# Prompt mixing phase: attention heads start earlier, the chunk outer products split into separate steps, norm squares issued sooner, and mixer weight loads moved behind the first projection pair

A Trainium2 kernel in raw Bass, reviewed for correctness before it was run.

## The reference

~~~python
import math
import jax
import jax.numpy as jnp
from jax import lax
import numpy as np
D_MODEL = 1024
BATCH = 1
SEQ = 1024
DEPTH = 1
DEC_BATCH = 8
DEC_SEQ = 16
PAST_LEN = 256
CHUNK = 64
N_META = 16
Q_BLOCK = 128
RWKV_HEAD_DIM = 64
RWKV_WIDTH = D_MODEL // 2
RWKV_HEADS = RWKV_WIDTH // RWKV_HEAD_DIM
DECAY_LORA = 64
AAA_LORA = 64
GATE_LORA = 128
DECAY_SCALE = 0.6065306597126334
V_HEAD = 64
MLA_WIDTH = D_MODEL - RWKV_WIDTH
MLA_HEADS = MLA_WIDTH // V_HEAD
Q_LORA = 384
KV_LORA = 256
QK_NOPE = 64
QK_ROPE = 32
ATTN_SCALE = (QK_NOPE + QK_ROPE) ** -0.5
ROPE_THETA = 10000.0
MIX_WIDTH = RWKV_WIDTH + MLA_WIDTH
C_RWKV = 3 * RWKV_WIDTH + DECAY_LORA + AAA_LORA + GATE_LORA
C_MLA = Q_LORA + KV_LORA + QK_ROPE
C_IN = C_RWKV + C_MLA
D_FF = 4 * D_MODEL
LN_EPS = 1e-5
RMS_EPS = 1e-6
GN_EPS = 64e-5
DEEPNORM_ALPHA = (2.0 * DEPTH) ** 0.25
DEEPNORM_BETA = (8.0 * DEPTH) ** -0.25
NEG_INF = -1e30
kernel_name = 'hymba_rwkv7_mla_streaming_encoder_step'
def _layernorm(x, g, b):
    xf = x.astype(jnp.float32)
    mu = jnp.mean(xf, -1, keepdims=True)
    var = jnp.mean(jnp.square(xf - mu), -1, keepdims=True)
    return ((xf - mu) * lax.rsqrt(var + LN_EPS) * g + b).astype(x.dtype)
def _rmsnorm(x, g):
    xf = x.astype(jnp.float32)
    return (xf * lax.rsqrt(jnp.mean(xf * xf, -1, keepdims=True) + RMS_EPS) * g).astype(x.dtype)
def _rope_tables(pos):
    inv = ROPE_THETA ** (-jnp.arange(0, QK_ROPE, 2, dtype=jnp.float32) / QK_ROPE)
    ang = pos.astype(jnp.float32)[:, None] * inv[None, :]
    return jnp.cos(ang), jnp.sin(ang)
def _rope(x, cos, sin):
    half = QK_ROPE // 2
    x1, x2 = x[..., :half], x[..., half:]
    return jnp.concatenate([x1 * cos - x2 * sin, x1 * sin + x2 * cos], axis=-1).astype(x.dtype)
def _project(xn, shift_prev, w_in, mu_shift):
    p = jnp.einsum('bld,dc->blc', xn, w_in)
    pr, pm = p[..., :C_RWKV], p[..., C_RWKV:]
    prev = jnp.concatenate([shift_prev.astype(pr.dtype), pr[:, :-1]], axis=1)
    return pr + mu_shift * (prev - pr), pm, pr[:, -1:]
def _rwkv7(pr_s, s0, w_decay_up, decay_base, w_aaa_up, aaa_base, w_gate_up, k_k, k_a, r_k, gn_g, gn_b):
    f32 = jnp.float32
    p = pr_s.astype(f32)
    b, l, _ = p.shape
    W = RWKV_WIDTH
    o_ad = 3 * W + DECAY_LORA
    o_gd = o_ad + AAA_LORA
    r, k, v = p[..., :W], p[..., W:2 * W], p[..., 2 * W:3 * W]
    wd, ad, gd = p[..., 3 * W:o_ad], p[..., o_ad:o_gd], p[..., o_gd:]
    w = jnp.exp(-DECAY_SCALE * jax.nn.sigmoid(decay_base + jnp.tanh(wd) @ w_decay_up))
    a = jax.nn.sigmoid(aaa_base + ad @ w_aaa_up)
    g = jax.nn.sigmoid(gd) @ w_gate_up
    heads = lambda t: t.reshape(b, l, RWKV_HEADS, RWKV_HEAD_DIM)
    kk = heads(k * k_k)
    kk = kk / jnp.maximum(jnp.sqrt(jnp.sum(kk * kk, -1, keepdims=True)), 1e-12)
    kt = k * (1.0 + (a - 1.0) * k_a)
    tm = lambda t: jnp.moveaxis(t, 1, 0)
    xs = (tm(heads(r)), tm(heads(w)), tm(heads(kt)), tm(heads(v)), tm(kk), tm(heads(a)))
    def step(S, inp):
        r_t, w_t, k_t, v_t, kk_t, a_t = inp
        sa = jnp.einsum('bhij,bhj->bhi', S, -kk_t)
        S = S * w_t[..., None, :] + sa[..., :, None] * (kk_t * a_t)[..., None, :] + v_t[..., :, None] * k_t[..., None, :]
        return S, jnp.einsum('bhij,bhj->bhi', S, r_t)
    S, ys = lax.scan(step, s0.astype(f32), xs)
    y = jnp.moveaxis(ys, 0, 1)
    mu = jnp.mean(y, -1, keepdims=True)
    var = jnp.mean(jnp.square(y - mu), -1, keepdims=True)
    yn = ((y - mu) * lax.rsqrt(var + GN_EPS)).reshape(b, l, W) * gn_g + gn_b
    bonus = (jnp.sum(heads(r * kt * r_k), -1, keepdims=True) * heads(v)).reshape(b, l, W)
    return ((yn + bonus) * g).astype(pr_s.dtype), S
def _mla_q(pm, q_norm_g, w_qb, cos, sin):
    b, l, _ = pm.shape
    q = jnp.einsum('blr,rc->blc', _rmsnorm(pm[..., :Q_LORA], q_norm_g), w_qb)
    q = q.reshape(b, l, MLA_HEADS, QK_NOPE + QK_ROPE)
    return q[..., :QK_NOPE], _rope(q[..., QK_NOPE:], cos[None, :, None], sin[None, :, None])
def _mla_latent(pm, kv_norm_g, cos, sin):
    c = _rmsnorm(pm[..., Q_LORA:Q_LORA + KV_LORA], kv_norm_g)
    kr = _rope(pm[..., Q_LORA + KV_LORA:], cos[None], sin[None])
    return c, kr
def _mla_expand(c, w_kvb):
    b, l, _ = c.shape
    kv = jnp.einsum('blr,rc->blc', c, w_kvb).reshape(b, l, MLA_HEADS, QK_NOPE + V_HEAD)
    return kv[..., :QK_NOPE], kv[..., QK_NOPE:]
def _mla_attend(q_nope, q_rope, k_nope, k_rope, v, mask):
    s = jnp.einsum('bqhd,bkhd->bhqk', q_nope, k_nope) + jnp.einsum('bqhr,bkr->bhqk', q_rope, k_rope)
    s = s.astype(jnp.float32) * ATTN_SCALE
    if mask is not None:
        s = jnp.where(mask, s, NEG_INF)
    p = jax.nn.softmax(s, axis=-1).astype(v.dtype)
    return jnp.einsum('bhqk,bkhd->bqhd', p, v)
def _mla_prompt_attention(qn, qr, kn, kr, v, cid):
    b, l = qn.shape[0], qn.shape[1]
    seq = l - N_META
    meta_o = _mla_attend(qn[:, :N_META], qr[:, :N_META], kn[:, :N_META], kr[:, :N_META], v[:, :N_META], None)
    n_blk = seq // Q_BLOCK
    blocks = lambda t: jnp.moveaxis(t[:, N_META:].reshape((b, n_blk, Q_BLOCK) + t.shape[2:]), 1, 0)
    cq = cid[N_META:].reshape(n_blk, Q_BLOCK)
    def one_block(args):
        qn_i, qr_i, cq_i = args
        mask = cid[None, :] <= cq_i[:, None]
        return _mla_attend(qn_i, qr_i, kn, kr, v, mask)
    o = lax.map(one_block, (blocks(qn), blocks(qr), cq))
    o = jnp.moveaxis(o, 0, 1).reshape(b, seq, MLA_HEADS, V_HEAD)
    return jnp.concatenate([meta_o, o], axis=1)
def _merge(o_rw, o_at, mla_out_g, w_out):
    b, l = o_rw.shape[0], o_rw.shape[1]
    o_at = _rmsnorm(o_at.reshape(b, l, MLA_WIDTH), mla_out_g).astype(o_rw.dtype)
    return jnp.einsum('blc,cd->bld', jnp.concatenate([o_rw, o_at], axis=-1), w_out)
def _post(x, mix, ln1_g, ln1_b, w_up, w_down, ln2_g, ln2_b):
    h = _layernorm(DEEPNORM_ALPHA * x + mix, ln1_g, ln1_b)
    f = jnp.einsum('blf,fd->bld', jnp.square(jax.nn.relu(jnp.einsum('bld,df->blf', h, w_up))), w_down)
    return _layernorm(DEEPNORM_ALPHA * h + f, ln2_g, ln2_b)
def setup_inputs(seed: int = 0) -> dict:
    key = jax.random.key(seed)
    keys = jax.random.split(key, 40)
    def nrm(i, shape, scale=1.0):
        return scale * jax.random.normal(keys[i], shape, jnp.float32)
    Dp = DEPTH
    return {
        'x_prompt': nrm(0, (BATCH, SEQ, D_MODEL)),
        'x_sample': nrm(1, (DEC_BATCH, DEC_SEQ, D_MODEL)),
        'cache_mla_latent': nrm(2, (Dp, DEC_BATCH, PAST_LEN, KV_LORA)),
        'cache_mla_rope': nrm(3, (Dp, DEC_BATCH, PAST_LEN, QK_ROPE)),
        'state_rwkv': nrm(4, (Dp, DEC_BATCH, RWKV_HEADS, RWKV_HEAD_DIM, RWKV_HEAD_DIM), 0.1),
        'state_shift': nrm(5, (Dp, DEC_BATCH, 1, C_RWKV)),
        'meta_tokens': nrm(6, (N_META, D_MODEL)),
        'ln_in_g': 1.0 + nrm(7, (D_MODEL,), 0.05),
        'ln_in_b': nrm(8, (D_MODEL,), 0.02),
        'w_in': nrm(9, (Dp, D_MODEL, C_IN), D_MODEL ** -0.5),
        'mu_shift': jax.random.uniform(keys[10], (Dp, C_RWKV), jnp.float32),
        'w_decay_up': nrm(11, (Dp, DECAY_LORA, RWKV_WIDTH), DECAY_LORA ** -0.5),
        'decay_base': nrm(12, (Dp, RWKV_WIDTH), 0.5),
        'w_aaa_up': nrm(13, (Dp, AAA_LORA, RWKV_WIDTH), AAA_LORA ** -0.5),
        'aaa_base': nrm(14, (Dp, RWKV_WIDTH), 0.5),
        'w_gate_up': nrm(15, (Dp, GATE_LORA, RWKV_WIDTH), GATE_LORA ** -0.5),
        'k_k': 0.85 + nrm(16, (Dp, RWKV_WIDTH), 0.1),
        'k_a': 1.0 + nrm(17, (Dp, RWKV_WIDTH), 0.1),
        'r_k': nrm(18, (Dp, RWKV_WIDTH), 0.1),
        'gn_g': 1.0 + nrm(19, (Dp, RWKV_WIDTH), 0.05),
        'gn_b': nrm(20, (Dp, RWKV_WIDTH), 0.02),
        'q_norm_g': 1.0 + nrm(21, (Dp, Q_LORA), 0.05),
        'w_qb': nrm(22, (Dp, Q_LORA, MLA_HEADS * (QK_NOPE + QK_ROPE)), Q_LORA ** -0.5),
        'kv_norm_g': 1.0 + nrm(23, (Dp, KV_LORA), 0.05),
        'w_kvb': nrm(24, (Dp, KV_LORA, MLA_HEADS * (QK_NOPE + V_HEAD)), KV_LORA ** -0.5),
        'mla_out_g': 1.0 + nrm(25, (Dp, MLA_WIDTH), 0.05),
        'w_out': nrm(26, (Dp, MIX_WIDTH, D_MODEL), DEEPNORM_BETA * MIX_WIDTH ** -0.5),
        'ln1_g': 1.0 + nrm(27, (Dp, D_MODEL), 0.05),
        'ln1_b': nrm(28, (Dp, D_MODEL), 0.02),
        'w_up': nrm(29, (Dp, D_MODEL, D_FF), D_MODEL ** -0.5),
        'w_down': nrm(30, (Dp, D_FF, D_MODEL), DEEPNORM_BETA * D_FF ** -0.5),
        'ln2_g': 1.0 + nrm(31, (Dp, D_MODEL), 0.05),
        'ln2_b': nrm(32, (Dp, D_MODEL), 0.02),
    }
def reference(x_prompt, x_sample, cache_mla_latent, cache_mla_rope, state_rwkv, state_shift,
              meta_tokens, ln_in_g, ln_in_b, w_in, mu_shift, w_decay_up, decay_base, w_aaa_up,
              aaa_base, w_gate_up, k_k, k_a, r_k, gn_g, gn_b, q_norm_g, w_qb, kv_norm_g, w_kvb,
              mla_out_g, w_out, ln1_g, ln1_b, w_up, w_down, ln2_g, ln2_b):
    b_p, seq = x_prompt.shape[0], x_prompt.shape[1]
    b_s, dec_seq = x_sample.shape[0], x_sample.shape[1]
    meta = jnp.broadcast_to(meta_tokens.astype(x_prompt.dtype)[None], (b_p, N_META, D_MODEL))
    hp = _layernorm(jnp.concatenate([meta, x_prompt], axis=1), ln_in_g, ln_in_b)
    hs = _layernorm(x_sample, ln_in_g, ln_in_b)
    cos_p, sin_p = _rope_tables(jnp.arange(N_META + seq))
    cos_s, sin_s = _rope_tables(PAST_LEN + jnp.arange(dec_seq))
    cid_p = jnp.concatenate([jnp.full((N_META,), -1, jnp.int32), jnp.arange(seq, dtype=jnp.int32) // CHUNK])
    lat_p, rope_p, wkv_p, shift_p = [], [], [], []
    lat_s, rope_s, wkv_s, shift_s = [], [], [], []
    for l in range(DEPTH):
        rw = (w_decay_up[l], decay_base[l], w_aaa_up[l], aaa_base[l], w_gate_up[l],
              k_k[l], k_a[l], r_k[l], gn_g[l], gn_b[l])
        post = (ln1_g[l], ln1_b[l], w_up[l], w_down[l], ln2_g[l], ln2_b[l])
        pr, pm, last = _project(hp, jnp.zeros((b_p, 1, C_RWKV), hp.dtype), w_in[l], mu_shift[l])
        o_rw, s_fin = _rwkv7(pr, jnp.zeros((b_p, RWKV_HEADS, RWKV_HEAD_DIM, RWKV_HEAD_DIM), jnp.float32), *rw)
        qn, qr = _mla_q(pm, q_norm_g[l], w_qb[l], cos_p, sin_p)
        c_p, kr_p = _mla_latent(pm, kv_norm_g[l], cos_p, sin_p)
        kn, vv = _mla_expand(c_p, w_kvb[l])
        o_at = _mla_prompt_attention(qn, qr, kn, kr_p, vv, cid_p)
        hp = _post(hp, _merge(o_rw, o_at, mla_out_g[l], w_out[l]), *post)
        lat_p.append(c_p)
        rope_p.append(kr_p)
        wkv_p.append(s_fin.astype(x_prompt.dtype))
        shift_p.append(last)
        pr, pm, last = _project(hs, state_shift[l], w_in[l], mu_shift[l])
        o_rw, s_fin = _rwkv7(pr, state_rwkv[l], *rw)
        qn, qr = _mla_q(pm, q_norm_g[l], w_qb[l], cos_s, sin_s)
        c_s, kr_s = _mla_latent(pm, kv_norm_g[l], cos_s, sin_s)
        c_all = jnp.concatenate([cache_mla_latent[l].astype(c_s.dtype), c_s], axis=1)
        kr_all = jnp.concatenate([cache_mla_rope[l].astype(kr_s.dtype), kr_s], axis=1)
        kn, vv = _mla_expand(c_all, w_kvb[l])
        o_at = _mla_attend(qn, qr, kn, kr_all, vv, None)
        hs = _post(hs, _merge(o_rw, o_at, mla_out_g[l], w_out[l]), *post)
        lat_s.append(c_s)
        rope_s.append(kr_s)
        wkv_s.append(s_fin.astype(state_rwkv.dtype))
        shift_s.append(last)
    y_prompt = hp[:, N_META:]
    y_sample = hs
    return (y_prompt, y_sample,
            jnp.stack(lat_p), jnp.stack(rope_p), jnp.stack(wkv_p), jnp.stack(shift_p),
            jnp.stack(lat_s), jnp.stack(rope_s), jnp.stack(wkv_s), jnp.stack(shift_s))
_drawn_inputs = setup_inputs
def setup_inputs(seed=0):
    import zlib
    import numpy as np
    out = dict(_drawn_inputs(seed))
    spreads = {}
    factors = {'gn_g': 6.479, 'gn_b': 28.356, 'q_norm_g': 3.456, 'mla_out_g': 3.258, 'ln2_b': 2.747}
    for name, (base, spread) in spreads.items():
        noise = np.random.default_rng([zlib.crc32(name.encode()), seed]).standard_normal(out[name].shape)
        drawn = base * np.exp(spread * noise) if base else spread * noise
        out[name] = jnp.asarray(drawn.astype(out[name].dtype))
    for name, factor in factors.items():
        out[name] = (out[name] * factor).astype(out[name].dtype)
    return out
~~~

## The kernel before

This version passed the check below.

Parts that the change does not touch are left out, as marked.

~~~python
from contextlib import ExitStack
import numpy as np
import concourse.bass as bass
from concourse import mybir
F32 = mybir.dt.float32
F32R = mybir.dt.float32r
I32 = mybir.dt.int32
ALU = mybir.AluOpType
ACT = mybir.ActivationFunctionType
X = mybir.AxisListType.X
P = 128
D = 1024
KD = D // P
META = 16
SEQ = 1024
DEC_B, DEC_T = 8, 16
PAST = 256
SAMPLE = DEC_B * DEC_T
PROMPT = META + SEQ
TOKENS = PROMPT + SAMPLE
HEADS, HD = 8, 64
W = HEADS * HD
PAIRS = HEADS // 2
LORA = 64
C_RWKV = 3 * W + 2 * LORA + P
Q_LORA, KV_LORA, ROPE, NOPE = 384, 256, 32, 64
C_IN = C_RWKV + Q_LORA + KV_LORA + ROPE
QH = NOPE + ROPE
D_FF = 4 * D
ALPHA = 2.0 ** 0.25
LN_EPS, RMS_EPS, GN_EPS = 1e-5, 1e-6, 64e-5
DECAY = 0.6065306597126334
SCALE = QH ** -0.5
RSQRT_SEED = 0x5F3759DF
TILES = [(0, META)] + [(META + P * i, P) for i in range(SEQ // P + 1)]
LAST = len(TILES) - 1
class Semaphores:
    def __init__(self, nc, all_, prefix):
        self.nc, self.all, self.prefix, self.known = nc, all_, prefix, {}
    def __call__(self, name):
        if name not in self.known:
            self.known[name] = self.nc.alloc_semaphore(name=self.prefix + name)
# ... lines 43 to 66 left out
CH = C_IN // 8
N_CH = C_IN // CH
WINDOWS = [(P * w, 0) for w in range(TOKENS // P)] + [(TOKENS - P, P - TOKENS % P)]
NW = len(WINDOWS)
def phase_project(nc, io, M):
    with ExitStack() as ctx:
        def sb(name, shape, dt=F32):
            return ctx.enter_context(nc.sbuf_tensor(name, shape, dt))
        S = Semaphores(nc, io["semaphores"], "a_")
# ... lines 76 to 86 left out
        pT = [ctx.enter_context(nc.psum_tensor(f"a_pT{i}", [P, 4, P], F32)) for i in range(2)]
        pO = [ctx.enter_context(nc.psum_tensor(f"a_pO{i}", [P, 512], F32)) for i in range(4)]
# ... lines 89 to 97 left out
        def _(sp):
            def load_w(c, slot):
                sp.dma_start(w_raw[slot][:, :, :], w_in[:, :, bass.ds(c * CH, CH)]).then_inc(S(f"w_landed{slot}"), 16)
            def store_p(c, half, w):
                (r0, skip), slot = WINDOWS[w], (NW * half + w) % 4
                sp.wait_ge(S("p_drained"), c * NW + w + 1)
                sp.dma_start(io["p"][1 + r0 + skip:1 + r0 + P, bass.ds(c * CH, CH)],
                             out[slot][skip:P, :]).then_inc(S(f"p_stored{slot}"), 16)
            def pair(c, more):
                for half in range(2):
                    if more:
# ... lines 109 to 112 left out
            sp.dma_start(ident[:, :], io["ident"]).then_inc(S("ident_landed"), 16)
            for i, (t0, n) in enumerate(TILES):
                if i >= 2:
                    sp.wait_ge(S("h_normed"), i - 1)
                sp.dma_start(x[i % 2][0:n, :], x_rows(i)).then_inc(S(f"x_landed{i % 2}"), 16)
                if i == 0:
                    sp.dma_start(g_row[:, :], bcast(io["ln_in_g"])).then_inc(S("gb_landed"), 16)
                    sp.dma_start(b_row[:, :], bcast(io["ln_in_b"])).then_inc(S("gb_landed"), 16)
                    load_w(0, 0)
                    load_w(1, 1)
            sp.wait_ge(S("zero_set"), 1)
            sp.dma_start(io["p"][0].rearrange("(c n) -> c n", n=CH), zero[:, :]).then_inc(S("zero_stored"), 16)
            for dst, src in mix_loads(io, M):
                sp.dma_start(dst, src).then_inc(S("weights_landed"), 16)
            pair(0, True)
            with sp.Fori(1, N_CH // 2 - 1) as j:
                pair(2 * j, True)
            pair(N_CH - 2, False)
            sp.wait_ge(S("zero_stored"), 16)
            sp.wait_ge(S("weights_landed"), 16 * len(mix_loads(io, M)))
            for slot in range(4):
                sp.wait_ge(S(f"p_stored{slot}"), 16 * (NW * N_CH // 4))
            rows = io["p"][1 + PROMPT:1 + TOKENS, 0:C_RWKV].rearrange("(b t) c -> b t c", b=DEC_B)
            prev = io["prev"].rearrange("(b t) c -> b t c", b=DEC_B)
            sp.dma_start(prev[:, 1:DEC_T, :], rows[:, 0:DEC_T - 1, :]).then_inc(S("shift_copied"), 16)
            sp.dma_start(prev[:, 0, :], io["state_shift"][0, :, 0, :]).then_inc(S("shift_copied"), 16)
            sp.dma_start(io["o_shift_s"][0, :, 0, :], rows[:, DEC_T - 1, :]).then_inc(S("shift_copied"), 16)
# ... lines 140 to 157 left out
        def _(act):
# ... lines 159 to 167 left out
            def drain(c, half, w, store=True):
# ... lines 169 to 172 left out
                act.activation(out[u % 4][:, :], pO[u % 4][:, 0:CH], ACT.Copy).then_inc(S("p_drained"), 1)
            def pair(c, more):
                for half in range(2):
                    for w in range(NW):
                        drain(c + half, half, w)
                        if w == 1 and (half == 0 or more):
                            w_high(c + half + 1, 1 - half)
            w_high(0, 0)
# ... lines 181 to 193 left out
        def _(dve):
            step = Steps(dve, S("dve_step"))
            def w_low(c, slot):
                dve.wait_ge(S("w_hi"), c + 1)
                dve.tensor_tensor(w_lo[slot][:, :, :], w_raw[slot][:, :, :], w_hi[slot][:, :, :].bitcast(F32),
                                  ALU.subtract).then_inc(S("w_lo"), 1)
            def norm(i):
                t0, n = TILES[i]
                dve.wait_ge(S(f"x_landed{i % 2}"), 16 * (i // 2 + 1))
# ... lines 203 to 230 left out
        def _(pe):
            def turn(i):
                t0, n = TILES[i]
                pe.wait_ge(S("h_ready"), i + 1)
# ... lines 235 to 241 left out
            def project(c, half, w, first=False):
# ... lines 243 to 250 left out
                last.then_inc(S("p_filled"), 1)
            def pair(c):
                for half in range(2):
                    pe.wait_ge(S("w_lo"), c + half + 1)
# ... lines 255 to 271 left out
BLK = 3
N_BLK = (SEQ + SAMPLE) // (BLK * P)
NT = BLK * P
NF = D_FF // P
UNITS = 2 * BLK
FIRST_DOWN = KD * N_BLK
def phase_mlp(nc, io):
    with ExitStack() as ctx:
        def sb(name, shape, dt=F32):
            return ctx.enter_context(nc.sbuf_tensor(name, shape, dt))
        S = Semaphores(nc, io["semaphores"], "c_")
# ... lines 283 to 300 left out
        pY = [ctx.enter_context(nc.psum_tensor(f"c_pY{i}", [P, 512], F32)) for i in range(UNITS)]
        pU = [ctx.enter_context(nc.psum_tensor(f"c_pU{i}", [P, 512], F32)) for i in range(2)]
# ... lines 303 to 537 left out
        def _(pe):
            def turn(n, units=range(UNITS)):
                b = n % N_BLK
                for u in units:
# ... lines 542 to 552 left out
                    last.then_inc(S("turned"), 1)
            def add_rows(r, slot, lhs, first=False, final=False):
                pe.wait_ge(S("row_lo"), r + 1)
                for t in range(BLK):
# ... lines 557 to 591 left out
            for b in range(N_BLK):
                pe.wait_ge(S("zT_lo"), UNITS * (N_BLK + b + 1))
                up(b, 0, 0, first=b == 0)
                up(b, 1, 1, first=b == 0)
                pe.wait_ge(S("h1_summed" if b == 0 else "y_summed"), UNITS * (N_BLK if b == 0 else b))
                for u in range(UNITS):
                    pe.matmul(pY[u][:, :], zero[:, 0:P], zero[:, :], start=True, stop=False, skip_group_check=True)
# ... lines 599 to 609 left out
CHUNK = 64
HALF = -0.5 * DECAY
LEVELS = {META: 3, P: 5}
N_CONST = 5
C_LOWER, C_UPPER, C_UPPER_EQ, C_IDENT, C_TWICE = range(N_CONST)
# ... lines 615 to 639 left out
ROWS_EARLY = (("k_k", W), ("k_a", W), ("r_k", W), ("gn_g", W), ("gn_b", W), ("kv_norm_g", KV_LORA), ("mla_out_g", W))
def mix_weights(sb):
    M = {
# ... lines 643 to 662 left out
        (M["waaa"][0:LORA, :], io["w_aaa_up"][0]), (M["waaa"][LORA:LORA + 1, :], io["aaa_base"]),
        (M["wgate"][:, :], io["w_gate_up"][0]),
        (M["w_qb"][:, :, :], io["w_qb"][0].rearrange("(k p) n -> p k n", p=P)),
        (M["w_kvb"][:, :, :], io["w_kvb"][0].rearrange("(k p) n -> p k n", p=P)),
        (M["mu"][:, :], bcast(io["mu_shift"][0])),
    ] + [(M[r][:, :], bcast(io[r][0])) for r, _ in ROWS_EARLY]
def schedule(vector=False):
    prepare = [["shift", "norm"], ["turn_latent", "lora"], ["turn_lora", "key_squares"],
               ["key_norm", "lora_up", "latent_keys"],
               ["keys", "decay", "latent_rest"], ["products"]]
    norm = [[], ["mean"], ["variance"], ["gate_out"], [], ["finish"]]
    count = len(TILES) - 1
    steps = [("shift_diff", 0, None)] + [(s, 0, None) for piece in prepare for s in piece]
    steps += [("turn_sides", 0, None), ("turn", 0, None)]
    for i in range(count):
        beside = [[(s, i - 1, None) for s in (norm[m] if i > 1 else [])]
                  + [(s, i + 1, None) for s in (prepare[m] if i + 1 < count else [])] for m in range(len(prepare))]
        attend = lambda name, v: [(name, i, v)] if i and v >= 0 else []
        steps += attend("score", 0) + [("shift_diff", i + 1, None)] * (i + 1 < count) + [("gram", i, None)]
        levels = LEVELS[TILES[i][1]]
        for v in range(levels):
            late = [step for step in beside[v] if not vector or step[0] == "latent_keys"]
            steps += [("newton_t", i, v)] + [step for step in beside[v] if step not in late]
            steps += attend("weights", v - 1) + [("newton_x", i, v)] + attend("values", v - 1)
            steps += (attend("score", v) if v else []) + late
        v = levels - 1
        for c in range(1 if i == 0 else 2):
            steps += [("scan_z", i, c)] + attend("weights", v) + [("scan_sa", i, c)] + attend("values", v)
            steps += attend("score", v + 1) + [("scan_s", i, c)]
            if c == 0:
                steps += [step for piece in beside[levels:] for step in piece]
            v += 1
        following = i + 1 < count
        steps += [("turn_sides", i + 1, None)] * following + attend("weights", v) + attend("values", v)
        steps += attend("score", v + 1) + [("turn", i + 1, None)] * following
        if i:
            steps += attend("weights", v + 1) + attend("values", v + 1) + [("merge", i, None)]
    return steps + [(s, count - 1, None) for piece in norm for s in piece]
def phase_mix_prompt(nc, io, M):
    with ExitStack() as ctx:
        def sb(name, shape, dt=F32):
            return ctx.enter_context(nc.sbuf_tensor(name, shape, dt))
        def psum(name, shape):
            return ctx.enter_context(nc.psum_tensor(name, shape, F32))
        S = Semaphores(nc, io["semaphores"], "b_")
        pr = [sb(f"b_pr{i}", [P, C_IN]) for i in range(2)]
        prev = sb("b_prev", [P, 4 * W])
        w_inc, w_inv, w_ex, kk = (prev[:, W * m:W * m + W] for m in range(4))
        table = sb("b_table", [P, 2 * ROPE])
# ... lines 712 to 716 left out
        KT, RT = sb("b_KT", [P, PAIRS, P]), sb("b_RT", [P, PAIRS, P])
        khBT = sb("b_khBT", [P, 2 * W])
        khT, BT = (khBT[:, W * m:W * m + W].rearrange("p (k n) -> p k n", k=PAIRS) for m in range(2))
        q = khBT[:, 0:HEADS * QH].rearrange("p (h d) -> p h d", d=QH)
        qt = khBT[:, HEADS * QH:HEADS * (QH + ROPE)].rearrange("p (h d) -> p h d", d=ROPE)
        BTn = td[:, :].rearrange("p (k n) -> p k n", k=PAIRS)
        IA, X0, XA, F, PT = (sb(f"b_{n}", [P, HEADS, P]) for n in ("IA", "X0", "XA", "F", "PT"))
        zr, SA = sb("b_zr", [P, W]), sb("b_SA", [P, W])
        state = sb("b_state", [P, PAIRS, HD])
# ... lines 726 to 737 left out
        SC = psum("b_SC", [P, SEQ])
        O, Y, Z = psum("b_O", [P, 512]), psum("b_Y", [P, 512]), psum("b_Z", [P, 512])
        J = Jobs(S, [psum(f"b_R{i}", [P, 512]) for i in range(3)], "b")
        ident = M["const"][:, C_IDENT, :]
        lower, upper, upper_eq, twice = (M["const"][:, m, :] for m in (C_LOWER, C_UPPER, C_UPPER_EQ, C_TWICE))
        NP = len(TILES) - 1
        stat = sb("b_stat", [P, 80])
# ... lines 745 to 749 left out
        def bc(ap8, n):
            return ap8[0:n, :].unsqueeze(2).to_broadcast([n, HEADS, HD])
        def bc4(m, n):
            return m[0:n, 0:n].unsqueeze(1).to_broadcast([n, 4, n])
        def four(bank, n, rows=None):
            return bank[0:(n if rows is None else rows), 0:4 * n].rearrange("p (k n) -> p k n", k=4)
        def chunk_no(i, c_):
            return 0 if i == 0 else 2 * i - 1 + c_
# ... lines 758 to 762 left out
        def _(pe):
            def times_state(i, out, lhs, R, odd, name, m):
                r = slice(HD * odd, HD * odd + HD)
                for k in range(PAIRS):
# ... lines 767 to 770 left out
            for step, i, v in schedule():
# ... lines 772 to 796 left out
                if step == "lora_up":
                    pe.wait_ge(S("laT_out"), i + 1)
                    J.wait_taken(pe, (i, "loraT"))
                    if i == 0:
                        pe.wait_ge(S("ones_set"), 1)
                    for name, lhs, rhs in (("dec", laT[:, 0, 0:n], M["wdec"]), ("aaa", laT[:, 1, 0:n], M["waaa"]),
                                           ("gate", lgT[:, 0:n], M["wgate"])):
                        bank = J.fill(pe, (i, name))
                        J.filled(pe.matmul(bank[0:n, :], lhs, rhs[:, :], start=True, stop=True))
                if step == "decay":
                    J.wait_taken(pe, (i, "dec"))
                    for name, tri in (("inc", upper_eq), ("ex", upper)):
                        bank = J.fill(pe, (i, name))
                        J.filled(pe.matmul(bank[0:n, :], tri[0:n, 0:n], td[0:n, :], start=True, stop=True))
# ... lines 811 to 825 left out
                if step == "latent_rest":
# ... lines 827 to 831 left out
                    if i:
                        J.wait_taken(pe, (i, "qnT"))
                        for g in range(2):
# ... lines 835 to 839 left out
                            J.filled(last)
                if step in ("turn_sides", "turn"):
                    if step == "turn" and i:
                        pe.wait_ge(S("q_ready"), i)
                        for g in range(2):
                            turns(("qT", g), lambda b: [(b[0:QH, k * n:k * n + n], q[0:n, 4 * g + k, :])
                                                        for k in range(4)])
                    for name, src in ((("KT", w_ex), ("RT", w_inc)) if step == "turn_sides" else (("khT", kt), ("BT", a))):
                        if name == "RT" and not i:
                            continue
                        pe.wait_ge(S(f"{name}_src"), i if name == "RT" else i + 1)
                        turns(name, lambda b: [(b[:, k * n:k * n + n], src[0:n, P * k:P * k + P]) for k in range(4)])
                if step == "gram":
                    pairs = [("A", KT, BT), ("AT", BTn, KT), ("C", khT, KT)]
                    if i:
                        pairs += [("Q", khT, RT), ("P", BT, RT)]
                    pe.wait_ge(S("BTp_out"), i + 1)
                    for name in ("KT", "khT", "BT") + (("RT",) if i else ()):
                        J.wait_taken(pe, (i, name))
                    for name, lhs, rhs in pairs:
                        for g in range(2):
                            bank = J.fill(pe, (i, name, g))
                            r = slice(HD * g, HD * g + HD)
                            for k in range(PAIRS):
                                last = pe.matmul(bank[0:n, k * n:k * n + n], lhs[r, k, 0:n], rhs[r, k, 0:n],
                                                 start=True, stop=True)
                            J.filled(last)
                    for g in range(2):
                        J.wait_taken(pe, (i, "C", g))
                    if i:
                        pe.wait_ge(S("zr_ready"), chunk_no(i, 0))
                    for h in range(HEADS):
                        pe.matmul(Z[0:n, HD * h:HD * h + HD], F[0:n, h, 0:n], V[:, HD * h:HD * h + HD],
                                  start=h == 0, stop=False, skip_group_check=True)
                    if i:
                        for g in range(2):
                            J.wait_taken(pe, (i, "Q", g))
                        if i >= 2:
                            pe.wait_ge(S("y_out"), i - 1)
                        for h in range(HEADS):
                            last = pe.matmul(Y[0:n, HD * h:HD * h + HD], XA[0:n, h, 0:n], V[:, HD * h:HD * h + HD],
                                             start=h == 0, stop=False, skip_group_check=True)
                    for g in range(2):
                        J.wait_taken(pe, (i, "A", g))
                        J.wait_taken(pe, (i, "AT", g))
                if step == "newton_t":
                    x = XA if v else X0
                    for g in range(2):
                        if v:
                            J.wait_taken(pe, (i, "X", v - 1, g))
                        bank = J.fill(pe, (i, "T", v, g))
                        for hh in range(4):
                            h = 4 * g + hh
                            last = pe.matmul(bank[0:n, hh * n:hh * n + n], x[0:n, h, 0:n], IA[0:n, h, 0:n],
                                             start=True, stop=True)
                        J.filled(last)
                if step == "newton_x":
                    x = XA if v else X0
                    for g in range(2):
                        J.wait_taken(pe, (i, "T", v, g))
# ... lines 900 to 905 left out
                if step in ("scan_z", "scan_sa", "scan_s"):
                    m = chunk_no(i, v)
                    R = slice(CHUNK * v, CHUNK * v + min(n, CHUNK))
                if step == "scan_z":
# ... lines 910 to 915 left out
                    pe.wait_ge(S("state_ready"), m + 1)
                    times_state(i, Z, KT, R, 0, "z_even", m)
                    times_state(i, Z, KT, R, 1, "z_ready", m)
                    if i:
                        times_state(i, Y, RT, R, 1, "y_odd", m - 1)
                        times_state(i, Y, RT, R, 0, "y_even", m - 1)
                if step == "scan_sa":
                    pe.wait_ge(S("zr_ready"), m + 1)
                    bank = J.fill(pe, (i, "SA", v))
                    for h in range(HEADS):
                        last = pe.matmul(bank[R, HD * h:HD * h + HD], XA[R, h, R], zr[R, HD * h:HD * h + HD],
                                         start=True, stop=True)
                    J.filled(last)
# ... lines 929 to 972 left out
                if step == "values":
                    for j, group in enumerate(key_jobs(i)):
                        J.wait_taken(pe, (i, ("PT", v, j)))
                        if v == 0 and j == 0:
                            J.wait_taken(pe, (i, "v"))
# ... lines 978 to 1043 left out
        def _(pool):
            step = Steps(pool, S("pool_step"))
            pool.memset(vbd[:, :], 0.0).then_inc(S("vbd_zero"), 1)
            for s, i, v in schedule():
# ... lines 1048 to 1050 left out
                a, kt, gate, bonus, wl = a_[i % 2], kt_[i % 2], gate_[i % 2], bonus_[i % 2], wl_[i % 2]
                if s == "shift_diff":
                    pool.wait_ge(S("sh_diff"), i + 1)
                    pool.tensor_tensor(prev[0:n, 0:C_RWKV], prev[0:n, 0:C_RWKV], M["mu"][0:n, :], ALU.mult).then_inc(S("sh_mu"), 1)
                if s == "norm":
                    pool.wait_ge(S("table_landed"), 16 * (i + 1))
                    pool.wait_ge(S(f"pr_landed{i % 2}"), 16 * (i // 2 + 1))
# ... lines 1058 to 1078 left out
                if s == "products":
# ... lines 1080 to 1083 left out
                    pool.tensor_tensor(bonus[0:n, :], bonus[0:n, :], M["gn_b"][0:n, :], ALU.add).then_inc(S("bonus_ready"), 1)
                if s == "latent_rest" and i:
                    J.wait_taken(pool, (i, "q", 0))
                    J.wait_taken(pool, (i, "q", 1))
# ... lines 1088 to 1091 left out
                    step(pool.tensor_tensor(qt[:, :, 16:32], q[:, :, NOPE:NOPE + 16], sb_, ALU.mult))
                    step(pool.tensor_tensor(q[:, :, NOPE:QH], q[:, :, NOPE:QH], cos, ALU.mult))
                    pool.tensor_tensor(q[:, :, NOPE:QH], q[:, :, NOPE:QH], qt, ALU.add).then_inc(S("q_ready"), 1)
                if s == "variance":
                    pool.wait_ge(S("yn_ready"), i)
                    pool.tensor_tensor(zr[:, :], zr[:, :], M["gn_g"][:, :], ALU.mult).then_inc(S("yg_ready"), 1)
        @block.scalar
        def _(act):
            for s, i, v in schedule():
                t0, n = TILES[i]
                p_ = pr[i % 2]
                a, kt, gate, bonus, wl = a_[i % 2], kt_[i % 2], gate_[i % 2], bonus_[i % 2], wl_[i % 2]
                if s == "norm":
                    act.wait_ge(S(f"pr_landed{i % 2}"), 16 * (i // 2 + 1))
                    if i:
                        act.wait_ge(S("sq_read"), i)
                        act.wait_ge(S("kk_ready"), i)
                    for m, (c0, width) in enumerate(((C_RWKV, Q_LORA), (C_RWKV + Q_LORA, KV_LORA))):
                        act.activation(tmp[0:n, 0:width], p_[0:n, c0:c0 + width], ACT.Square,
                                       accum_out=ssq[0:n, m:m + 1]).then_inc(S("ssq_ready"), 1)
                        act.wait_ge(S("ssq_ready"), 2 * i + m + 1)
                if s == "turn_latent":
                    bank = J.take(act, (i, "cT"))
                    act.activation(cT[:, :, 0:n], bank[:, 0:2 * n].rearrange("p (k n) -> p k n", k=2), ACT.Copy)\
                       .then_inc(S("cT_out"), 1)
# ... lines 1117 to 1135 left out
                if s == "lora_up":
                    if i:
                        J.wait_filled(act, (i - 1, "AT", 1))
                    if i >= 2:
                        act.wait_ge(S("state_ready"), chunk_no(i - 1, 0) + 1)
                    if i >= 3:
                        act.wait_ge(S("rw_out"), i - 2)
                    for name, dst in (("dec", td), ("aaa", a)):
                        bank = J.take(act, (i, name))
                        J.taken(act.activation(dst[0:n, :], bank[0:n, :], ACT.Tanh, scale=0.5), (i, name))
                    bank = J.take(act, (i, "gate"))
                    J.taken(act.activation(gate[0:n, :], bank[0:n, :], ACT.Copy), (i, "gate"))
                if s == "decay":
# ... lines 1149 to 1156 left out
                    bank = J.take(act, (i, "total"))
                    col = 4 if i == 0 else 3
                    J.taken(act.activation(wl[:, :, :], bank[:, 0:8].rearrange("p (g c) -> p g c", g=PAIRS), ACT.Exp,
                                           scale=HALF, bias=M["cvec"][:, col:col + 1]), (i, "total"))
# ... lines 1161 to 1176 left out
                if s == "turn":
                    bank = J.take(act, (i, "BT"))
                    act.activation(BT[:, :, 0:n], four(bank, n, P), ACT.Copy).then_inc(S("BTp_out"), 1)
                    J.taken(act.activation(BTn[:, :, 0:n], four(bank, n, P), ACT.Copy, scale=-1.0), (i, "BT"))
                    act.wait_ge(S("BTp_out"), i + 1)
# ... lines 1182 to 1185 left out
                if s == "scan_z":
                    m = chunk_no(i, v)
                    R = slice(CHUNK * v, CHUNK * v + min(n, CHUNK))
# ... lines 1189 to 1192 left out
                if s == "scan_s" and v == 1:
                    act.wait_ge(S("y_ready"), i)
                    act.activation(SA[:, :], Y[:, :], ACT.Copy).then_inc(S("y_out"), 1)
                if s == "mean":
                    act.wait_ge(S("yc_ready"), i)
# ... lines 1198 to 1232 left out
        def _(dve):
# ... lines 1234 to 1238 left out
            for s, i, v in schedule(vector=True):
# ... lines 1240 to 1276 left out
                if s == "key_norm":
                    dve.wait_ge(S("kksq_ready"), i + 1)
                    step(dve.tensor_reduce(n2[0:n, :], heads(tmp[0:n, :]), X, ALU.add))
                    step(dve.tensor_scalar(n2[0:n, :], n2[0:n, :], 1e-24, None, ALU.max))
                    rsqrt(dve, step, rk[0:n, :], n2[0:n, :], t8[0:n, :])
                    dve.tensor_tensor(heads(kk[0:n, :]), heads(kk[0:n, :]), bc(rk, n), ALU.mult).then_inc(S("kk_ready"), 1)
# ... lines 1283 to 1296 left out
                if s == "latent_keys":
                    for g in range(2):
                        bank = J.take(dve, (i, "kn", g))
                        J.taken(dve.tensor_copy(kTall[0:NOPE, 4 * g:4 * g + 4, t0:t0 + n], four(bank, n, NOPE)),
                                (i, "kn", g))
                if s == "turn_sides" and i:
                    bank = J.take(dve, (i, "RT"))
                    J.taken(dve.tensor_copy(RT[:, :, 0:n], four(bank, n, P)), (i, "RT"))
                if s == "turn":
                    if i:
                        for g in range(2):
                            bank = J.take(dve, (i, ("qT", g)))
                            J.taken(dve.tensor_copy(qT[:, 4 * g:4 * g + 4, :], four(bank, n, QH)), (i, ("qT", g)))
                    bank = J.take(dve, (i, "khT"))
                    J.taken(dve.tensor_copy(khT[:, :, 0:n], four(bank, n, P)), (i, "khT"))
                if s == "gram":
                    for name, dst, mask in (("A", IA, lower), ("AT", X0, upper)):
                        for g in range(2):
                            bank = J.take(dve, (i, name, g))
                            J.taken(dve.copy_predicated(dst[0:n, g:HEADS:2, 0:n], bc4(mask.bitcast(I32), n),
                                                        four(bank, n)), (i, name, g))
                    for name, dst, mask in (("C", F, upper), ("Q", XA, upper_eq), ("P", PT, upper_eq))[0:3 if i else 1]:
                        for g in range(2):
                            bank = J.take(dve, (i, name, g))
                            J.taken(dve.tensor_tensor(dst[0:n, g:HEADS:2, 0:n], four(bank, n), bc4(mask, n),
                                                      ALU.mult), (i, name, g))
                if s == "newton_t":
                    for g in range(2):
                        bank = J.take(dve, (i, "T", v, g))
                        J.taken(dve.scalar_tensor_tensor(F[0:n, 4 * g:4 * g + 4, 0:n], four(bank, n), -1.0,
                                                         bc4(twice, n), ALU.mult, ALU.add), (i, "T", v, g))
                if s == "scan_sa":
                    R = slice(CHUNK * v, CHUNK * v + min(n, CHUNK))
                    bank = J.take(dve, (i, "SA", v))
                    J.taken(dve.tensor_copy(SA[R, :], bank[R, :]), (i, "SA", v))
                if s == "scan_s":
                    m = chunk_no(i, v)
                    if v == 0:
# ... lines 1335 to 1344 left out
                if s == "mean":
                    dve.wait_ge(S("y_out"), i)
                    step(dve.tensor_reduce(mu8[:, :], heads(SA[:, :]), X, ALU.add))
                    step(dve.tensor_scalar(mu8[:, :], mu8[:, :], 1.0 / HD, None, ALU.mult))
                    dve.tensor_tensor(heads(zr[:, :]), heads(SA[:, :]), bc(mu8, n), ALU.subtract)\
                       .then_inc(S("yc_ready"), 1)
# ... lines 1351 to 1356 left out
                if s == "gate_out":
# ... lines 1358 to 1360 left out
                    if i == 1:
                        dve.wait_ge(S("vbd_ready"), 16 * HEADS)
                    else:
                        dve.wait_ge(S("mix_stored"), 16 * (i - 1))
                    J.wait_taken(dve, (i, "gate"))
                    dve.tensor_tensor(mixed[:, 0:W], zr[:, :], gate[:, :], ALU.mult).then_inc(S("rw_out"), 1)
                if s == "score":
                    m = HEADS * (i - 1) + v
                    if v == 0:
# ... lines 1370 to 1373 left out
                    dve.tensor_scalar(nb[:, v:v + 1], mxc[:, v:v + 1], mm[:, v:v + 1], -SCALE, ALU.max, ALU.mult)\
                       .then_inc(S("nb_ready"), 1)
                if s == "merge":
                    dve.wait_ge(S("expm_done"), HEADS * i)
                    dve.tensor_tensor(den[:, :], rs[:, :], rsm[:, :], ALU.add).then_inc(S("den_ready"), 1)
# ... lines 1379 to 1391 left out
KEYS = PAST + DEC_T
LEVELS_S = 3
def sample_steps():
    def plain(*names):
        return [(n, None) for n in names]
    def picks(a, b):
        return [("pick", v) for v in range(a, b)]
    def attend(v):
        return [("weights", v)], [("context", v)] + ([("score", v + 1)] if v + 1 < DEC_B else [])
    steps = plain("shift_diff", "norm", "shift", "turn_latent", "lora", "queries", "turn_lora", "key_squares", "key_norm",
# ... lines 1402 to 1414 left out
def phase_mix_sample(nc, io, M):
    with ExitStack() as ctx:
        def sb(name, shape, dt=F32):
            return ctx.enter_context(nc.sbuf_tensor(name, shape, dt))
        def psum(name, shape):
            return ctx.enter_context(nc.psum_tensor(name, shape, F32))
        S = Semaphores(nc, io["semaphores"], "s_")
        B, T = DEC_B, DEC_T
# ... lines 1423 to 1456 left out
        O, Y, Z = psum("s_O", [P, 512]), psum("s_Y", [P, 512]), psum("s_Z", [P, 512])
        J = Jobs(S, [psum(f"s_R{i}", [P, 512]) for i in range(5)], "s")
# ... lines 1459 to 1465 left out
        def bc(ap8):
            return ap8.unsqueeze(2).to_broadcast([P, HEADS, HD])
        def bc4(m):
            return m.unsqueeze(1).to_broadcast([P, 4, P])
        def four(bank, rows=P):
            return bank[0:rows, 0:4 * P].rearrange("p (k n) -> p k n", k=4)
        def state_banks():
# ... lines 1473 to 1479 left out
        def _(pe):
# ... lines 1481 to 1485 left out
            for step, v in sample_steps():
# ... lines 1487 to 1547 left out
                if step == "gram":
# ... lines 1549 to 1566 left out
                    for g in range(2):
                        J.wait_taken(pe, ("A", g))
                        J.wait_taken(pe, ("AT", g))
                if step == "newton_t":
                    x = XA if v else X0
# ... lines 1572 to 1605 left out
                if step == "pick":
                    x, odd, g = state_banks()[v]
                    if v == 0:
                        J.wait_taken(pe, "KT")
                        J.wait_taken(pe, "RT")
                        pe.wait_ge(S("state_landed"), 16 * PAIRS)
                    bank = J.fill(pe, ("pick", v))
# ... lines 1613 to 1651 left out
                if step == "context":
                    J.wait_taken(pe, ("PT", v))
                    pe.wait_ge(S("lat_landed"), 32)
                    pe.wait_ge(S("latnew_landed"), 16 * B)
# ... lines 1656 to 1756 left out
        def _(act):
            for s, v in sample_steps():
# ... lines 1759 to 1809 left out
                if s == "turn":
                    bank = J.take(act, "KT")
                    J.taken(act.activation(KT[:, :, :], four(bank), ACT.Copy), "KT")
                    bank = J.take(act, "BT")
                    act.activation(BT[:, :, :], four(bank), ACT.Copy).then_inc(S("BTp_out"), 1)
                    J.taken(act.activation(BTn, four(bank), ACT.Copy, scale=-1.0), "BT")
                if s == "absorb":
# ... lines 1817 to 1828 left out
                if s == "score":
                    bank = J.take(act, ("SC", v))
                    act.wait_ge(S("nb_ready"), v + 1)
                    if v >= 2:
                        act.wait_ge(S("s_filled"), J.number[("PT", v - 2)] + 1)
                    J.taken(act.activation(Pb[v % 2][:, :], bank[:, 0:KEYS], ACT.Exp, scale=SCALE, bias=nb[:, v:v + 1],
                                           accum_out=rs[:, v:v + 1]), ("SC", v))
# ... lines 1836 to 1850 left out
        def _(dve):
# ... lines 1852 to 1855 left out
            for s, v in sample_steps():
# ... lines 1857 to 1901 left out
                if s == "turn_queries":
                    for g in range(2):
                        bank = J.take(dve, ("qT", g))
                        dve.tensor_copy(qnopeT[:, 4 * g:4 * g + 4, :], four(bank, NOPE)).then_inc(S("qnope_out"), 1)
                        src = bank[NOPE:QH, :].rearrange("p (h b t) -> p h b t", h=4, b=B)
                        J.taken(dve.tensor_copy(qropeT[:, :, 4 * g:4 * g + 4, :].rearrange("p b h t -> p h b t"), src),
# ... lines 1908 to 1923 left out
                if s == "score":
                    bank = J.take(dve, ("SC", v))
                    step(dve.tensor_reduce(nb[:, v:v + 1], bank[:, 0:KEYS], X, ALU.max))
                    dve.tensor_scalar(nb[:, v:v + 1], nb[:, v:v + 1], -SCALE, None, ALU.mult).then_inc(S("nb_ready"), 1)
                if s == "weights":
                    J.wait_taken(dve, ("SC", v))
# ... lines 1930 to 1995 left out
def constants():
# ... lines 1997 to 2015 left out
    pos = np.concatenate([np.arange(PROMPT), np.tile(PAST + np.arange(DEC_T), DEC_B)]).astype(np.float32)
# ... lines 2017 to 2022 left out
OUTS = {
# ... lines 2024 to 2029 left out
SCRATCH = {"h": (TOKENS, D), "p": (TOKENS + 1, C_IN), "prev": (SAMPLE, C_RWKV), "mix": (SEQ + SAMPLE, D)}
def build(nc, io):
# ... lines 2032 to 2036 left out
    with ExitStack() as ctx:
        def sb(name, shape, dt=F32):
            return ctx.enter_context(nc.sbuf_tensor(name, shape, dt))
        M = mix_weights(sb)
# ... lines 2041 to 2045 left out
def kernel(**inputs):
# ... lines 2047 to 2061 left out
    io = {n: nc.dram_tensor(n, a.shape, F32, kind="ExternalInput").ap() for n, a in arrays.items()}
    io.update({n: nc.dram_tensor(n, shape, F32, kind="ExternalOutput").ap() for n, shape in OUTS.items()})
    io.update({n: nc.dram_tensor(f"scratch_{n}", shape, F32, kind="Internal").ap() for n, shape in SCRATCH.items()})
# ... lines 2065 to 2070 left out
~~~

## The change

The single `gram` step becomes `outer_a`, `outer_c`, `outer_q`, `outer_qv` and `outer_p`, so that of these only `outer_a` and `outer_c` stand in front of the Newton inversion. The output-side products Q and P run beside the first three Newton levels, and Q borrows `PT` until P replaces it. Attention for the tile starts two heads earlier and ends inside the second scan chunk, which leaves turns and merge back to back. ScalarE's squares of the next tile become their own early step, and the mixer weights are loaded after the first projection pair so they do not delay it.

~~~diff
--- before.py
+++ after.py
@@ -121,11 +121,11 @@
                     load_w(0, 0)
                     load_w(1, 1)
             sp.wait_ge(S("zero_set"), 1)
             sp.dma_start(io["p"][0].rearrange("(c n) -> c n", n=CH), zero[:, :]).then_inc(S("zero_stored"), 16)
+            pair(0, True)
             for dst, src in mix_loads(io, M):
                 sp.dma_start(dst, src).then_inc(S("weights_landed"), 16)
-            pair(0, True)
             with sp.Fori(1, N_CH // 2 - 1) as j:
                 pair(2 * j, True)
             pair(N_CH - 2, False)
             sp.wait_ge(S("zero_stored"), 16)
@@ -671,33 +671,34 @@
                ["key_norm", "lora_up", "latent_keys"],
                ["keys", "decay", "latent_rest"], ["products"]]
     norm = [[], ["mean"], ["variance"], ["gate_out"], [], ["finish"]]
     count = len(TILES) - 1
-    steps = [("shift_diff", 0, None)] + [(s, 0, None) for piece in prepare for s in piece]
+    steps = [("shift_diff", 0, None), ("squares", 0, None)] + [(s, 0, None) for piece in prepare for s in piece]
     steps += [("turn_sides", 0, None), ("turn", 0, None)]
     for i in range(count):
         beside = [[(s, i - 1, None) for s in (norm[m] if i > 1 else [])]
                   + [(s, i + 1, None) for s in (prepare[m] if i + 1 < count else [])] for m in range(len(prepare))]
-        attend = lambda name, v: [(name, i, v)] if i and v >= 0 else []
-        steps += attend("score", 0) + [("shift_diff", i + 1, None)] * (i + 1 < count) + [("gram", i, None)]
+        attend = lambda name, v: [(name, i, v)] if i and v < HEADS else []
+        outputs = [[("outer_q", i, None)], [("outer_qv", i, None)], [("outer_p", i, None)], [], []] if i else [[]] * 5
+        steps += attend("score", 0) + [("shift_diff", i + 1, None), ("squares", i + 1, None)] * (i + 1 < count) + [("outer_a", i, None)]
+        steps += attend("weights", 0) + attend("values", 0) + attend("score", 1) + [("outer_c", i, None)]
         levels = LEVELS[TILES[i][1]]
         for v in range(levels):
             late = [step for step in beside[v] if not vector or step[0] == "latent_keys"]
             steps += [("newton_t", i, v)] + [step for step in beside[v] if step not in late]
-            steps += attend("weights", v - 1) + [("newton_x", i, v)] + attend("values", v - 1)
-            steps += (attend("score", v) if v else []) + late
-        v = levels - 1
+            steps += attend("weights", v + 1) + [("newton_x", i, v)] + attend("values", v + 1)
+            steps += attend("score", v + 2) + outputs[v] + late
+        v = levels + 1
         for c in range(1 if i == 0 else 2):
             steps += [("scan_z", i, c)] + attend("weights", v) + [("scan_sa", i, c)] + attend("values", v)
             steps += attend("score", v + 1) + [("scan_s", i, c)]
             if c == 0:
                 steps += [step for piece in beside[levels:] for step in piece]
             v += 1
-        following = i + 1 < count
-        steps += [("turn_sides", i + 1, None)] * following + attend("weights", v) + attend("values", v)
-        steps += attend("score", v + 1) + [("turn", i + 1, None)] * following
+        if i + 1 < count:
+            steps += [("turn_sides", i + 1, None), ("turn", i + 1, None)]
         if i:
-            steps += attend("weights", v + 1) + attend("values", v + 1) + [("merge", i, None)]
+            steps.append(("merge", i, None))
     return steps + [(s, count - 1, None) for piece in norm for s in piece]
 def phase_mix_prompt(nc, io, M):
     with ExitStack() as ctx:
         def sb(name, shape, dt=F32):
@@ -848,38 +849,40 @@
                         if name == "RT" and not i:
                             continue
                         pe.wait_ge(S(f"{name}_src"), i if name == "RT" else i + 1)
                         turns(name, lambda b: [(b[:, k * n:k * n + n], src[0:n, P * k:P * k + P]) for k in range(4)])
-                if step == "gram":
-                    pairs = [("A", KT, BT), ("AT", BTn, KT), ("C", khT, KT)]
-                    if i:
-                        pairs += [("Q", khT, RT), ("P", BT, RT)]
+                outer = {"outer_a": [("A", KT, BT), ("AT", BTn, KT)], "outer_c": [("C", khT, KT)],
+                         "outer_q": [("Q", khT, RT)], "outer_p": [("P", BT, RT)]}
+                if step == "outer_a":
                     pe.wait_ge(S("BTp_out"), i + 1)
                     for name in ("KT", "khT", "BT") + (("RT",) if i else ()):
                         J.wait_taken(pe, (i, name))
-                    for name, lhs, rhs in pairs:
+                if step in outer:
+                    for name, lhs, rhs in outer[step]:
                         for g in range(2):
                             bank = J.fill(pe, (i, name, g))
                             r = slice(HD * g, HD * g + HD)
                             for k in range(PAIRS):
                                 last = pe.matmul(bank[0:n, k * n:k * n + n], lhs[r, k, 0:n], rhs[r, k, 0:n],
                                                  start=True, stop=True)
                             J.filled(last)
+                if step == "outer_c":
                     for g in range(2):
                         J.wait_taken(pe, (i, "C", g))
                     if i:
                         pe.wait_ge(S("zr_ready"), chunk_no(i, 0))
                     for h in range(HEADS):
                         pe.matmul(Z[0:n, HD * h:HD * h + HD], F[0:n, h, 0:n], V[:, HD * h:HD * h + HD],
                                   start=h == 0, stop=False, skip_group_check=True)
-                    if i:
-                        for g in range(2):
-                            J.wait_taken(pe, (i, "Q", g))
-                        if i >= 2:
-                            pe.wait_ge(S("y_out"), i - 1)
-                        for h in range(HEADS):
-                            last = pe.matmul(Y[0:n, HD * h:HD * h + HD], XA[0:n, h, 0:n], V[:, HD * h:HD * h + HD],
-                                             start=h == 0, stop=False, skip_group_check=True)
+                if step == "outer_qv":
+                    for g in range(2):
+                        J.wait_taken(pe, (i, "Q", g))
+                    if i >= 2:
+                        pe.wait_ge(S("y_out"), i - 1)
+                    for h in range(HEADS):
+                        last = pe.matmul(Y[0:n, HD * h:HD * h + HD], PT[0:n, h, 0:n], V[:, HD * h:HD * h + HD],
+                                         start=h == 0, stop=False, skip_group_check=True)
+                if step == "newton_t" and v == 0:
                     for g in range(2):
                         J.wait_taken(pe, (i, "A", g))
                         J.wait_taken(pe, (i, "AT", g))
                 if step == "newton_t":
@@ -1100,9 +1103,9 @@
             for s, i, v in schedule():
                 t0, n = TILES[i]
                 p_ = pr[i % 2]
                 a, kt, gate, bonus, wl = a_[i % 2], kt_[i % 2], gate_[i % 2], bonus_[i % 2], wl_[i % 2]
-                if s == "norm":
+                if s == "squares":
                     act.wait_ge(S(f"pr_landed{i % 2}"), 16 * (i // 2 + 1))
                     if i:
                         act.wait_ge(S("sq_read"), i)
                         act.wait_ge(S("kk_ready"), i)
@@ -1308,19 +1311,21 @@
                             bank = J.take(dve, (i, ("qT", g)))
                             J.taken(dve.tensor_copy(qT[:, 4 * g:4 * g + 4, :], four(bank, n, QH)), (i, ("qT", g)))
                     bank = J.take(dve, (i, "khT"))
                     J.taken(dve.tensor_copy(khT[:, :, 0:n], four(bank, n, P)), (i, "khT"))
-                if s == "gram":
+                if s == "outer_a":
                     for name, dst, mask in (("A", IA, lower), ("AT", X0, upper)):
                         for g in range(2):
                             bank = J.take(dve, (i, name, g))
                             J.taken(dve.copy_predicated(dst[0:n, g:HEADS:2, 0:n], bc4(mask.bitcast(I32), n),
                                                         four(bank, n)), (i, name, g))
-                    for name, dst, mask in (("C", F, upper), ("Q", XA, upper_eq), ("P", PT, upper_eq))[0:3 if i else 1]:
-                        for g in range(2):
-                            bank = J.take(dve, (i, name, g))
-                            J.taken(dve.tensor_tensor(dst[0:n, g:HEADS:2, 0:n], four(bank, n), bc4(mask, n),
-                                                      ALU.mult), (i, name, g))
+                masked = {"outer_c": ("C", F, upper), "outer_q": ("Q", PT, upper_eq), "outer_p": ("P", PT, upper_eq)}
+                if s in masked:
+                    name, dst, mask = masked[s]
+                    for g in range(2):
+                        bank = J.take(dve, (i, name, g))
+                        J.taken(dve.tensor_tensor(dst[0:n, g:HEADS:2, 0:n], four(bank, n), bc4(mask, n),
+                                                  ALU.mult), (i, name, g))
                 if s == "newton_t":
                     for g in range(2):
                         bank = J.take(dve, (i, "T", v, g))
                         J.taken(dve.scalar_tensor_tensor(F[0:n, 4 * g:4 * g + 4, 0:n], four(bank, n), -1.0,
~~~

## The check

The check is the build for the chip, then a run in the instruction-level simulator with its race detector on. The run must end, and the outputs must be finite and agree with the reference within bounds. The ways it can end:

A. it passes
B. a data race: two accesses to the same memory (SBUF, PSUM or DRAM) that nothing orders, a PSUM bank conflict among them
C. a semaphore race: a wait that different increments can meet, or an increment or clear that is not ordered with a wait and can change what the wait sees
D. deadlock or hang: instructions wait on each other for ever, whether the build finds the cycle, the simulator stops, or the run times out
E. NaN or inf turns up in an output or on the way
F. wrong values: finite, but they differ from the reference by more than the check allows
G. a read of memory that was never written or still holds another tile's data, or an access out of bounds
H. the build refuses the kernel: no space, an operand or instruction that the hardware rules do not allow, or a check of the builder such as low-precision accumulation
I. the chip stops the program with an error

## The review, before the run

**Head count.** For i ≥ 1 there are five levels. Score 0, weights 0, values 0 and score 1 come first. Levels 0 to 4 issue weights and values 1 to 5 and scores 2 to 6. With `v = levels + 1` = 6, the scan chunks issue weights 6, score 7 and weights 7. Score 8 is dropped by `v < HEADS`. Each head appears once and in order. Tile 0 gets no attention, no Q and no P.

**`PT` shared by Q and P.** DVE writes Q after its bank is filled, and PE waits `J.wait_taken(pe, (i, "Q", g))` before `outer_qv`. DVE overwrites `PT` only after `J.take(dve, (i, "P", g))`. PE fills P after the Q·V matmuls in its own order, and matmuls complete in order. The old code relied on the same rule for `F`, read by the Z matmuls and then rewritten in `newton_t`. The next tile's Q fill follows `scan_s`, the last reader of P.

**Operands that live longer.** `khT` and `BT` share `khBT` with `q` and `qt`. They are now read until `outer_p` at level 2. The next `q` comes from banks PE fills in `latent_rest`, at level 4 or later, so the overwrite follows the reads. `BTn` shares `td`. It is read only in `outer_a`, and `J.wait_filled(act, (i - 1, "AT", 1))` still guards it. `RT` is replaced only in the next `turn_sides`.

**`Y`, `Z`, `XA`, `IA`, `X0`.** The `y_out` wait moved with the first matmul into `Y`, and that matmul still precedes `scan_z`. `Z` keeps its `zr_ready` wait. `XA` is now written only by the Newton result. The A and AT waits moved to `newton_t` at v = 0, ahead of the first read of `IA` and `X0`.

**`O`.** `values(i, 0)` now follows `outer_a` and `weights(i, 0)` directly. There are three ring banks, and A and AT are four jobs. The fourth fill therefore needs A0 taken by DVE, after DVE's previous merge. The PT jobs also need ScalarE's exponentials, after ScalarE's merge. The old contents of `O` are drained on the DVE route.

**Hang at level 0.** This is the riskiest place. ScalarE's `score(2)` needs `nb_ready` from DVE, and DVE first runs `norm(i+1)`, which needs ScalarE's squares. Left in `norm`, the squares would sit behind that score in ScalarE's stream and close a cycle. The `squares` step runs before `outer_a`, so there is no cycle. Its waits on `sq_read` and `kk_ready` name work of the previous preparation. Its `pr_landed` wait adds no new dependency, because `shift_diff(i+1)` already needed that tile before the gram takes.

**Ring order elsewhere.** In DVE's order `outer_q` comes after its level-0 side work and `score(2)`. PE fills Q after `score(2)` too, so fills and takes agree. At level 2, P0, P1 and the lora turn fit three banks. Later levels keep the former pattern with larger head numbers.

**Early squares and `tmp`.** Least trust goes here. ScalarE used to run these after `newton_x(i, 0)`, which ordered it behind much of DVE's work. Now explicit waits order `tmp` and `ssq`. The visible last reader of `tmp` is `key_norm`, covered by `kk_ready`; `sq_read` covers `ssq`. A left-out user of `tmp` in `products` could race on tile 1, where no score precedes the squares. The explicit `kk_ready` wait, redundant in the old order, suggests that the reuse was synchronised deliberately.

**Projection loads.** `weights_landed` is waited on for its full count at the end of the visible SP stream. The `M` tensors are allocated outside the phase. Moving the DMAs behind `pair(0, True)` changes no count.

**Numerics.** Masks and products are unchanged. Q and P use the same `upper_eq` mask and cover the full range read.

Chances: A 75%, B 8%, C 1%, D 9%, E 1%, F 3%, G 1%, H 1%, I 1%.
Forecast: A

## The result

The version passed the check.

## Which parts matter

Each of these was run through the same check:

- the change without its part at lines 125 to 675 (from `for dst, src in mix_loads(io, M):`) of the kernel before: deadlocked ("DeadlockException: Deadlock detected! / simulate(): machine quiescent with 36 timeline(s) still parked — deadlock: /   core 0 I-2880: parked on SemWait { wait: SyncWait { sync_type: semaphore, id: 100, ant_name: Some("b_c_ready"), wait_mode: sem_ge_imm, wait_value: Some(1), wait_reg: None }, receive_overhead_ns: 12 }")

## Why

**Squares of every tile.** The rename moves ScalarE's two `ACT.Square` activations from `norm` to `squares`, so each tile now needs its own `squares` entry. `count` is 9. Tile 0 is named in the opening list: `steps = [("shift_diff", 0, None), ("squares", 0, None)]`. The loop adds `("squares", i + 1, None)` under `(i + 1 < count)` for tiles 1 to 8. That makes nine entries and 18 increments of `ssq_ready`, matching the in-line waits of `2 * i + m + 1`.

The run with lines 125 to 675 undone settles one side of this. That part holds the load move of lines 125 to 127 and the list entry of line 675. Without it, no step named `squares` exists for tile 0. The run deadlocked with a wait parked on `b_c_ready` at 1, in the prompt mixing phase.

In code order, `norm` of tile 0 comes before `turn_latent` of tile 0. The missing squares belong in front of both, and the first squares left in the list are tile 1's, after all of tile 0's preparation. A first value of `c_ready` that never arrives fits this. The lines that raise and wait on `c_ready` are left out, so the link from `ssq_ready` to it is an inference. The tool names no engine.

**Place of the squares.** At level 0, ScalarE's list for i from 1 to 7 runs `score` of head 2 before the late pieces, `norm(i + 1)` among them. VectorE's list, with `vector=True`, runs `norm(i + 1)` before `score` of head 2. VectorE's lines for `norm` and ScalarE's lines for `score` are left out, so the two waits are inferred. With the squares left in `norm`, VectorE at `norm` would then wait for squares that ScalarE holds behind its score. That score would wait for the `nb_ready` that VectorE raises after `norm`. Putting `squares` before `outer_a` breaks that ring. The old schedule had no score inside level 0. This slip was not run.

**One buffer for Q and P.** The masked Q goes into `PT`. TensorE waits `J.wait_taken(pe, (i, "Q", g))` before it reads `PT` in `outer_qv`. VectorE writes P into `PT` only after `J.take(dve, (i, "P", g))`, and TensorE fills P one level later than the Q·V matmuls. The Trainium skill's PSUM page says matmuls complete in program order, so the fill of P implies that the reads of Q are over. Filling P ahead of `outer_qv` would take that order away (not run).

**Newton operands.** The waits for A and AT moved to `if step == "newton_t" and v == 0:`, ahead of the first reads of `X0` and `IA`. `XA` no longer carries Q, so the Newton result is its only content in the lines shown.

**Head count.** The levels issue weights 1 to 5 and scores 2 to 6. The scan chunks start at `v = levels + 1` = 6 and finish with weights 7. `v < HEADS` drops score 8. With the old starting value `levels - 1`, heads would be issued twice (not run).

**Open points.** The full version passed with the race detector on, so the early reuse of `tmp` and `ssq` is ordered in that run. The visible guards include the waits on `sq_read` and `kk_ready`. No run shows whether both are needed. The load move was never taken out alone. Its full count is still waited for through `sp.wait_ge(S("weights_landed"), 16 * len(mix_loads(io, M)))`.

## On a chip

The pass says nothing of speed: whether the earlier heads and the later weight loads save time on a chip rests on nothing shown. The reuse of `PT` leans on matmuls completing in program order, which the Trainium skill's PSUM page states for the hardware.

## The review in hindsight

The forecast was right. The step that decided it was the level-0 trace: "Left in `norm`, the squares would sit behind that score in ScalarE's stream and close a cycle." It compared the two engines' orders and gave a likely reason for the new step, though the waits it relies on are in left-out lines and that ring was not run. The `PT` argument and the head count also agree with the code.

One real gap remains. The review said "The `squares` step runs before `outer_a`" and never counted the entries tile by tile. The loop supplies only tiles 1 to 8; tile 0 depends on the single entry in the opening list. The run without that part deadlocked at the first `c_ready`, so this was a place to close by counting.

The place given least trust, the early use of `tmp`, raised no race in the full version.

## What to carry to other kernels

When work is moved out of one scheduled step into a step of its own, count the new step's entries for every tile, the opening one included; here the version without the part that holds tile 0's entry deadlocked. When engines run different orderings of one schedule, lay the two lists beside each other and see whether a wait in one stands before the work that the other needs first. When a buffer is handed to a second product, check that the second fill comes after the first product's reads in the TensorE's own order, and that the write into the buffer waits for that fill.
